# A change to a kernel

A Trainium2 kernel in Tile for eight cores. Each change is traced through the code before it is run; then its result is given, and at the end why.

## The reference

~~~python
import jax, jax.numpy as jnp
from jax import lax
import numpy as np
D_MODEL = 2048
BATCH = 1
SEQ = 256
DEPTH = 2
EPS = 1e-6
N_EVEN = (DEPTH + 1) // 2
N_ODD = DEPTH // 2
D_CONV = D_MODEL // 2
D_POOL = D_MODEL - D_CONV
CONV_WIDTH = 31
POOL_WINDOWS = (2, 4, 8, 16)
POOL_GROUPS = len(POOL_WINDOWS)
POOL_GROUP_DIM = D_POOL // POOL_GROUPS
D_IN = 2 * D_CONV + D_POOL
FOURIER_GROUPS = 8
FOURIER_GROUP_DIM = D_MODEL // FOURIER_GROUPS
D_FF = 4 * D_MODEL
PLE_DIM = 256
kernel_name = "hybrid_conv_pool_fourier_encoder"
def rms_norm(x, g):
    x32 = x.astype(jnp.float32)
    y = x32 * lax.rsqrt(jnp.mean(x32 * x32, axis=-1, keepdims=True) + EPS)
    return (y * g.astype(jnp.float32)).astype(x.dtype)
def layer_norm(x, g, b):
    x32 = x.astype(jnp.float32)
    mu = jnp.mean(x32, axis=-1, keepdims=True)
    xc = x32 - mu
    y = xc * lax.rsqrt(jnp.mean(xc * xc, axis=-1, keepdims=True) + EPS)
    return (y * g.astype(jnp.float32) + b.astype(jnp.float32)).astype(x.dtype)
def conformer_conv(u, conv_w, conv_b, ln_g, ln_b):
    a, gate = jnp.split(u, 2, axis=-1)
    v = a * jax.nn.sigmoid(gate)
    half = CONV_WIDTH // 2
    v = lax.conv_general_dilated(
        v, conv_w[:, None, :], window_strides=(1,), padding=[(half, half)],
        dimension_numbers=("NWC", "WIO", "NWC"), feature_group_count=D_CONV) + conv_b
    return jax.nn.silu(layer_norm(v, ln_g, ln_b))
def multiscale_pool(u, pool_w, pool_scale):
    b, s, _ = u.shape
    ug = u.reshape(b, s, POOL_GROUPS, POOL_GROUP_DIM)
    ug32 = ug.astype(jnp.float32)
    cs = jnp.concatenate([jnp.zeros((b, 1, POOL_GROUPS, POOL_GROUP_DIM), jnp.float32),
                          jnp.cumsum(ug32, axis=1)], axis=1)
    t = np.arange(s)
    means = []
    for gi, win in enumerate(POOL_WINDOWS):
        lo = np.clip(t - win // 2, 0, s - 1)
        hi = np.clip(t + win // 2 - 1, 0, s - 1) + 1
        cnt = (hi - lo).astype(np.float32)[None, :, None]
        csg = cs[:, :, gi]
        means.append((csg[:, hi] - csg[:, lo]) / cnt)
    mixed = (jnp.stack(means, axis=2) - ug32).astype(u.dtype)
    y = jnp.einsum("bsgc,gcd->bsgd", mixed, pool_w).reshape(b, s, D_POOL)
    return y * pool_scale
def fourier_mix(h):
    b, s, d = h.shape
    hg = h.reshape(b, s, FOURIER_GROUPS, FOURIER_GROUP_DIM).astype(jnp.float32)
    f = jnp.fft.fftn(hg, axes=(1, 3), norm="ortho").real
    return f.reshape(b, s, d).astype(h.dtype)
def setup_float32(seed: int = 0) -> dict:
    key = jax.random.key(0)
    ks = iter(jax.random.split(key, 32))
    def w(shape, fan_in):
        return jax.random.normal(next(ks), shape, jnp.float32) * (fan_in ** -0.5)
    def gain(shape):
        return 1.0 + 0.1 * jax.random.normal(next(ks), shape, jnp.float32)
    def small(shape):
        return 0.02 * jax.random.normal(next(ks), shape, jnp.float32)
    return {
        "x": jax.random.normal(next(ks), (BATCH, SEQ, D_MODEL), jnp.float32),
        "p": jax.random.normal(next(ks), (DEPTH, BATCH, SEQ, PLE_DIM), jnp.float32),
        "ev_norm": gain((N_EVEN, D_MODEL)),
        "ev_w_in": w((N_EVEN, D_MODEL, D_IN), D_MODEL),
        "ev_conv_w": w((N_EVEN, CONV_WIDTH, D_CONV), CONV_WIDTH),
        "ev_conv_b": small((N_EVEN, D_CONV)),
        "ev_ln_g": gain((N_EVEN, D_CONV)),
        "ev_ln_b": small((N_EVEN, D_CONV)),
        "ev_pool_w": w((N_EVEN, POOL_GROUPS, POOL_GROUP_DIM, POOL_GROUP_DIM), POOL_GROUP_DIM),
        "ev_pool_scale": gain((N_EVEN, D_POOL)),
        "ev_w_out": w((N_EVEN, D_CONV + D_POOL, D_MODEL), D_CONV + D_POOL),
        "od_norm": gain((N_ODD, D_MODEL)),
        "od_w_out": w((N_ODD, D_MODEL, D_MODEL), D_MODEL),
        "mlp_norm": gain((DEPTH, D_MODEL)),
        "mlp_w1": w((DEPTH, D_MODEL, D_FF), D_MODEL),
        "mlp_w2": w((DEPTH, D_FF, D_MODEL), D_FF),
        "ple_norm": gain((DEPTH, D_MODEL)),
        "ple_w_gate": w((DEPTH, D_MODEL, D_MODEL), D_MODEL),
        "ple_w_proj": w((DEPTH, PLE_DIM, D_MODEL), PLE_DIM),
        "final_norm": gain((D_MODEL,)),
    }
def reference_float32(x, p, ev_norm, ev_w_in, ev_conv_w, ev_conv_b, ev_ln_g, ev_ln_b,
              ev_pool_w, ev_pool_scale, ev_w_out, od_norm, od_w_out,
              mlp_norm, mlp_w1, mlp_w2, ple_norm, ple_w_gate, ple_w_proj, final_norm):
    for i in range(DEPTH):
        j = i // 2
        if i % 2 == 0:
            h = rms_norm(x, ev_norm[j])
            u = h @ ev_w_in[j]
            y_conv = conformer_conv(u[..., :2 * D_CONV], ev_conv_w[j], ev_conv_b[j],
                                    ev_ln_g[j], ev_ln_b[j])
            y_pool = multiscale_pool(u[..., 2 * D_CONV:], ev_pool_w[j], ev_pool_scale[j])
            x = x + jnp.concatenate([y_conv, y_pool], axis=-1) @ ev_w_out[j]
        else:
            h = rms_norm(x, od_norm[j])
            x = x + fourier_mix(h) @ od_w_out[j]
        h = rms_norm(x, mlp_norm[i])
        x = x + jnp.square(jax.nn.relu(h @ mlp_w1[i])) @ mlp_w2[i]
        g = jax.nn.sigmoid(rms_norm(x, ple_norm[i]) @ ple_w_gate[i])
        x = x + g * (p[i] @ ple_w_proj[i])
    return rms_norm(x, final_norm)
_drawn_inputs = setup_float32
def setup_float32(seed=0):
    import zlib
    import numpy as np
    out = dict(_drawn_inputs(seed))
    spreads = {}
    factors = {'ev_conv_b': 4.056, 'ev_ln_b': 7.707, 'ple_norm': 3.903}
    for name, (base, spread) in spreads.items():
        noise = np.random.default_rng([zlib.crc32(name.encode()), seed]).standard_normal(out[name].shape)
        drawn = base * np.exp(spread * noise) if base else spread * noise
        out[name] = __import__('jax').numpy.asarray(drawn.astype(out[name].dtype))
    for name, factor in factors.items():
        out[name] = (out[name] * factor).astype(out[name].dtype)
    return out
def setup_inputs():
    return {k: jnp.asarray(v).astype(jnp.bfloat16) for k, v in setup_float32(0).items()}
def reference(**inputs):
    out = reference_float32(**{k: v.astype(jnp.float32) for k, v in inputs.items()})
    return jax.tree.map(lambda v: v.astype(jnp.bfloat16), out)
~~~

## The kernel

This version passes the check below.

~~~python
import numpy as np
import concourse.bass as bass
from concourse.masks import make_identity
from concourse import mybir
A = mybir.AluOpType
F = mybir.ActivationFunctionType
X = mybir.AxisListType.X
BF = mybir.dt.bfloat16
F32 = mybir.dt.float32
ALL = ("core_a", "core_b", "hbm")
GROUPS = [list(range(8))]
EPS = 1e-6
WINDOWS = (2, 4, 8, 16)
RT = 2048 ** -0.5
def input_shard_spec():
    return {
        "x": (None, None, ALL),
        "ev_norm": (None, ALL),
        "ev_w_in": (None, ALL, None),
        "ev_conv_w": (None, None, ALL),
        "ev_conv_b": (None, ALL),
        "ev_ln_g": (None, ALL),
        "ev_ln_b": (None, ALL),
        "ev_w_out": (None, None, ALL),
        "od_norm": (None, ALL),
        "od_w_out": (None, None, ALL),
        "mlp_norm": (None, ALL),
        "mlp_w1": (None, None, ALL),
        "mlp_w2": (None, ALL, None),
        "ple_norm": (None, ALL),
        "ple_w_gate": (None, None, ALL),
        "ple_w_proj": (None, None, ALL),
        "final_norm": (ALL,),
    }
def _bands():
    t = np.arange(256)
    out = np.zeros((8, 128, 2, 2, 256), np.float32)
    for c in range(8):
        win = WINDOWS[c // 2]
        lo = np.clip(t - win // 2, 0, 255)
        hi = np.clip(t + win // 2 - 1, 0, 255) + 1
        b = ((t[:, None] >= lo[None, :]) & (t[:, None] < hi[None, :])).astype(np.float32)
        b = b / (hi - lo)[None, :].astype(np.float32) - np.eye(256, dtype=np.float32)
        out[c, :, :, 0, :] = b.reshape(2, 128, 256).transpose(1, 0, 2)
    return out
def _bf16(a):
    import ml_dtypes
    return a.astype(ml_dtypes.bfloat16)
def kernel(tc, ins, outs):
    nc = tc.nc
    out = outs[0]
    pid = nc.sync.partition_id()
    V, S, P, T = nc.vector, nc.scalar, nc.gpsimd, nc.tensor
    band = _bands()
    hi = _bf16(band[:, :, :, 0, :])
    lo = _bf16(band[:, :, :, 0, :] - hi.astype(np.float32))
    band_d = nc.inline_tensor(np.ascontiguousarray(np.stack([hi, lo], axis=3)), name="band")
    n = np.arange(256)
    ang = 2 * np.pi * np.outer(n, n) / 256
    cs, sn = np.cos(ang) / 16, np.sin(ang) / 16
    dft_np = np.concatenate([cs, sn], axis=1).reshape(2, 128, 512).transpose(1, 0, 2)
    dft_d = nc.inline_tensor(_bf16(np.ascontiguousarray(dft_np)), name="dft")
    import contextlib
    with contextlib.ExitStack() as stack:
        pool = lambda nm, **k: stack.enter_context(tc.sbuf_pool(name=nm, bufs=1, **k))
        cst = pool("cst")
        wts = pool("wts")
        com = pool("com")
        tmp = stack.enter_context(tc.sbuf_pool(name="tmp", bufs=6))
        pacc = stack.enter_context(tc.psum_pool(name="pacc", bufs=1))
        psm = stack.enter_context(tc.psum_pool(name="psm", bufs=1))
        pwm = stack.enter_context(tc.psum_pool(name="pwm", bufs=1))
        import itertools
        turn_acc, turn_sm = itertools.cycle(range(4)), itertools.cycle(range(3))
        def acc(shape, nm="acc", dt=F32):
            return pacc.tile(shape, dt, name=nm, tag=f"acc{next(turn_acc)}")
        def sm(shape, nm="sm", dt=F32):
            return psm.tile(shape, dt, name=nm, tag=f"sm{next(turn_sm)}")
        early_cm = tc.sbuf_pool(name="early", bufs=1)
        early = early_cm.__enter__()
        stack.enter_context(tc.manual_schedule(engines={mybir.EngineType.PE, mybir.EngineType.Pool, mybir.EngineType.SP, mybir.EngineType.DVE, mybir.EngineType.Activation}))
        chain = []
        held = []
        depth = [3]
        def ld(dst, src, free=False):
            i = nc.sync.dma_start(out=dst, in_=src)
            while held:
                tc.add_manual_dep(i.ins, held.pop().ins.name, mybir.DependencyInfo(mybir.DependencyClass.Sync, mybir.DependencyReason.DATA), reason="load after an exchange")
            if len(chain) >= depth[0] and not free:
                tc.add_manual_dep(i.ins, chain[-depth[0]].ins.name, mybir.DependencyInfo(mybir.DependencyClass.Sync, mybir.DependencyReason.DATA), reason="few loads in flight")
            chain.append(i)
            return i
        idb = cst.tile([128, 128], BF, name="idb")
        xt = early.tile([128, 2, 256], BF, name="xt")
        nc.sync.dma_start(out=xt[:], in_=ins["x"][0].rearrange("(t p) n -> p t n", p=128))
        rowC = early.tile([31, 128], BF, name="rowC")
        rowA = early.tile([2, 128], BF, name="rowA")
        kp = lambda ap: ap.rearrange("(k p) -> k p", p=128)
        nc.scalar.dma_start(out=rowA[:], in_=kp(ins["ev_norm"][0]))
        nc.scalar.dma_start(out=rowC[0:31], in_=ins["ev_conv_w"][0])
        win = early.tile([128, 2, 3072], BF, name="win")
        rows = early.tile([21, 128], BF, name="rows")
        LNG, LNB, ODN, MLN, PLN, PSC, CVB = 0, 1, 2, 4, 8, 12, 20
        rowsrc = [(rows[LNG:LNG + 1], ins["ev_ln_g"][:, :]), (rows[LNB:LNB + 1], ins["ev_ln_b"][:, :]),
                  (rows[ODN:ODN + 2], kp(ins["od_norm"][0])), (rows[MLN:MLN + 4], kp(ins["mlp_norm"][:, :].flatten())),
                  (rows[PLN:PLN + 4], kp(ins["ple_norm"][:, :].flatten())), (rows[PSC:PSC + 8], kp(ins["ev_pool_scale"][0])), (rows[CVB:CVB + 1], ins["ev_conv_b"][:, :])]
        for q in (4, 5, 2, 3, 0, 1):
            ld(win[:, :, q * 512:(q + 1) * 512], ins["ev_w_in"][0, :, q * 512:(q + 1) * 512].rearrange("(k p) n -> p k n", p=128), free=True)
        bnd = early.tile([128, 2, 2, 256], BF, name="bnd")
        ld(bnd[:], band_d[bass.ds(pid, 1)].rearrange("o p k h n -> p (o k) h n"), free=True)
        for dst, src in rowsrc:
            nc.sync.dma_start(out=dst, in_=src)
        RX = [com.tile([128, 2, 8, 128], BF, name=f"RX{t}") for t in range(2)]
        RR = [com.tile([128, 2, 8, 128], BF, name=f"RR{t}") for t in range(2)]
        RY = [com.tile([128, 2, 8, 128], BF, name=f"RY{t}") for t in range(2)]
        RS0 = com.tile([128, 9, 2], F32, name="RS0")
        RLN = [com.tile([128, 9, 2], F32, name=f"RLN{t}") for t in range(2)]
        def small(nm):
            return [com.tile([128, 9, 1], F32, name=f"{nm}{t}") for t in range(2)]
        RSS, RS2, RS3, RS4 = [com.tile([128, 9, 2], F32, name=f"RSA{i}") for i in range(2)], [small("RSB"), small("RSB1")], small("RSC"), small("RSD")
        flat = lambda ts: [x[:] for x in ts]
        wide = lambda tl: tl[:].rearrange("p a r n -> p (a r n)").rearrange("p (r f) -> p r f", r=8)
        shared = flat(RX + RR + RY + [RS0] + RLN + RSS + RS2[0] + RS2[1] + RS3 + RS4)
        cc = stack.enter_context(tc.collective(replica_groups=GROUPS, shared_outs=shared, sems=56))
        sems = iter(cc.sems)
        def bc(dst, src):
            sem = next(sems)
            cc.remote_dma_broadcast_einops(dst, src, remote_sem=sem, repeat="R p f -> S p R f")
            cc.wait_inc(sem, 16, acquire=[dst])
        pair = []
        def bc2(dst, src):
            pair.append((dst, next(sems) if not pair else pair[0][1]))
            cc.remote_dma_broadcast_einops(dst, src, remote_sem=pair[0][1], repeat="R p f -> S p R f")
            if len(pair) == 2:
                cc.wait_inc(pair[0][1], 32, acquire=[d for d, _ in pair])
                pair.clear()
        def a2a(dst, src):
            sem = next(sems)
            cc.remote_dma_broadcast_einops(dst, src, remote_sem=sem, rearrange="R p S f -> S p R f")
            cc.wait_inc(sem, 16, acquire=[dst])
        wz = cst.tile([128, 512], BF, name="wz")
        V.memset(wz[:], 0.0)
        make_identity(nc, idb[:])
        mhalf = cst.tile([128, 2], F32, name="mhalf")
        V.memset(mhalf[:], -0.5)
        warm = cst.tile([128, 1], F32, name="warm")
        S.activation(warm[:], mhalf[:, 0:1], F.Sigmoid)
        oneb = cst.tile([128, 256], BF, name="oneb")
        V.memset(oneb[:], 1.0)
        vp = early.tile([128, 286], BF, name="vp")
        V.memset(vp[:], 0.0)
        for x in [RS0] + RSS + RS2[0] + RS2[1] + RS3 + RS4:
            V.memset(x[:, 8], EPS)
        for x in RLN:
            V.memset(x[:, 8, 0:1], 0.0)
            V.memset(x[:, 8, 1:2], EPS)
        pw = pwm.tile([128, 512], F32, name="pw")
        def keep(n):
            for _ in range(n):
                T.matmul(pw[:], wz[:, 0:128], wz[:], start=True, stop=True)
        keep(4)
        idf = cst.tile([128, 128], F32, name="idf")
        vecC = early.tile([128, 33], F32, name="vecC")
        vec = cst.tile([128, 21], F32, name="vec")
        def col(i):
            return vec[:, i:i + 1]
        def rsqrt(dst, src):
            P.tensor_tensor(dst, src, mhalf[:, 0:src.shape[1]], A.pow)
        def diag_pair(v):
            hi = tmp.tile([128, 128], BF, name="dgh", tag="dgh")
            lo = tmp.tile([128, 128], BF, name="dgl", tag="dgl")
            V.tensor_scalar(hi[:], idb[:], v, None, A.mult)
            V.scalar_tensor_tensor(lo[:], idf[:], v, hi[:], A.mult, A.subtract)
            return hi, lo
        def spread_mm(ps, pair):
            for j in range(2):
                T.matmul(ps, oneb[:, 0:128], pair[j][:], start=(j == 0), stop=(j == 1))
        def spread(v, nm, pl=cst):
            pair = diag_pair(v)
            def rest():
                ps = sm([128, 128], "sp")
                spread_mm(ps[:], pair)
                o = pl.tile([128, 128], F32, name=nm)
                V.tensor_copy(o[:], ps[:])
                return o
            return rest
        xr = cst.tile([128, 2, 2, 128], F32, name="xr")
        pva = sm([128, 2], "pva", BF)
        T.transpose(pva[:], rowA[:], idb[0:2, 0:2])
        V.tensor_copy(vecC[:, 31:33], pva[:])
        px = [acc([128, 256], "px", BF) for k in range(2)]
        for k in range(2):
            for t in range(2):
                T.transpose(px[k][:, t * 128:(t + 1) * 128], xt[:, t, k * 128:(k + 1) * 128], idb[:])
        keep(1)
        hT = early.tile([128, 2, 256], BF, name="hT")
        S.mul(hT[:, 0], px[0][:], vecC[:, 31:32])
        V.tensor_scalar(hT[:, 1], px[1][:], vecC[:, 32:33], None, A.mult)
        xTb = early.tile([128, 2, 256], BF, name="xTb")
        for k in range(2):
            V.tensor_copy(xTb[:, k], px[k][:])
        ss0 = com.tile([128, 2], F32, name="ss0")
        sqj = early.tile([128, 2, 256], BF, name="sqj")
        for t in range(2):
            S.activation(sqj[:, t], xt[:, t], F.Square, scale=RT, accum_out=ss0[:, t:t + 1])
        bc(RS0[:, 0:8], ss0[:])
        id32 = early.tile([128, 32], BF, name="id32")
        diag = early.tile([128, 32, 32], BF, name="diag")
        def diags(e, b, n):
            e.tensor_tensor(diag[:, b:b + n], id32[:].unsqueeze(1).broadcast_to([128, n, 32]), vecC[:, b:b + n].unsqueeze(2).broadcast_to([128, n, 32]), A.mult)
        def part_T(j, nm, mid=None):
            snd = early.tile([128, 8, 256], BF, name=nm)
            for b in range(0, 8, 2):
                ps = acc([128, 2, 256], "pin")
                for i in range(2):
                    for k in range(2):
                        c0 = j * 1024 + (b + i) * 128
                        T.matmul(ps[:, i], win[:, k, c0:c0 + 128], hT[:, k], start=(k == 0), stop=(k == 1))
                last = (S.copy if b % 4 else V.tensor_copy)(snd[:, b:b + 2], ps[:])
                if mid and b == 2:
                    mid()
            return snd, last
        def gather(src, nm):
            ps = acc([128, 256], nm)
            first = None
            for r in range(8):
                i = T.matmul(ps[:], idb[:], src[:, r], start=(r == 0), stop=(r == 7))
                first = first or i
            return ps, first
        RA, RG, RP, RM = wide(RX[0]), wide(RX[1]), wide(RY[0]), wide(RY[1])
        RC = [RR[0][:, t] for t in range(2)]
        plw = early.tile([128, 8, 256], BF, name="plw")
        wout = wts.tile([128, 16, 256], BF, name="wout", tag="wo")
        w1_0 = wts.tile([128, 4, 16, 256], BF, name="w1_0", tag="bigA")
        def load_wout(h, n=4):
            ld(wout[:, n * h:n * h + n], ins["ev_w_out"][0, n * h * 128:(h + 1) * n * 128].rearrange("(k p) n -> p k n", p=128))
        def load_w1(i, w, q0, q1):
            for q in range(q0, q1):
                m, k0 = q // 4, q % 4 * 4
                ld(w[:, m, k0:k0 + 4], ins["mlp_w1"][i, k0 * 128:(k0 + 4) * 128, m * 256:m * 256 + 256].rearrange("(k p) n -> p k n", p=128))
        mx = early.tile([128, 256], BF, name="mx")
        spp = early.tile([128, 8, 2, 128], BF, name="spp")
        for h in range(2):
            for t in range(2):
                ps = acc([128, 4, 128], "pip")
                for k in range(2):
                    T.matmul(ps[:].rearrange("p s n -> p (s n)"), hT[:, k, t * 128:(t + 1) * 128], win[:, k, 2048 + h * 512:2048 + h * 512 + 512], start=(k == 0), stop=(k == 1))
                if h == 0 and t == 0:
                    pv0 = sm([128, 31], "pv0", BF)
                    T.transpose(pv0[:], rowC[:], idb[0:31, 0:31])
                    V.tensor_copy(vecC[:, 0:31], pv0[:])
                (S.copy if t else V.tensor_copy)(spp[:, 4 * h:4 * h + 4, t, :], ps[:])
                if h == 0 and t == 0:
                    V.tensor_reduce(id32[:], idb[:].rearrange("p (g c) -> p c g", g=4), X, A.max)
                    diags(V, 0, 8)
                    diags(P, 8, 4)
        a2a(RP, spp[:].rearrange("p s t n -> p s (t n)"))
        s0 = tmp.tile([128, 2], F32, name="s0", tag="s")
        V.tensor_reduce(s0[:], RS0[:].rearrange("p r f -> p f r"), X, A.add)
        r0 = cst.tile([128, 2], F32, name="r0")
        rsqrt(r0[:], s0[:])
        V.tensor_copy(idf[:], idb[:])
        sgt, last = part_T(1, "sgt")
        a2a(RG, sgt[:])
        diags(P, 24, 7)
        diags(P, 12, 4)
        pairs = [diag_pair(r0[:, 0:1])]
        sa, last = part_T(0, "sa", lambda: pairs.append(diag_pair(r0[:, 1:2])))
        a2a(RA, sa[:])
        held.append(last)
        for h in range(2):
            ld(plw[:, 4 * h:4 * h + 4], ins["ev_pool_w"][0, 2 * h:2 * h + 2].rearrange("g (k p) n -> p (g k) n", p=128))
        r0b = early.tile([128, 256], F32, name="r0b")
        pr0 = sm([128, 256], "pr0")
        for t in range(2):
            spread_mm(pr0[:, t * 128:(t + 1) * 128], pairs[t])
        S.copy(r0b[:], pr0[:])
        diags(V, 16, 8)
        pu, _ = gather(RP, "pu")
        ub = early.tile([128, 2, 128], BF, name="ub")
        for t in range(2):
            V.tensor_scalar(ub[:, t], pu[:, t * 128:(t + 1) * 128], r0[:, t:t + 1], None, A.mult)
        pg, _ = gather(RG, "pg")
        gg = early.tile([128, 256], F32, name="gg")
        sg = early.tile([128, 256], F32, name="sg")
        V.tensor_tensor(gg[:], pg[:], r0b[:], A.mult)
        S.activation(sg[:], gg[:], F.Sigmoid)
        pv = sm([128, 21], "pv", BF)
        T.transpose(pv[:], rows[:], idb[0:21, 0:21])
        V.tensor_copy(vec[:], pv[:])
        V.tensor_scalar(diag[:, 31], id32[:], col(CVB), None, A.mult)
        V.tensor_tensor(sg[:], sg[:], r0b[:], A.mult)
        pm = acc([128, 256], "pm")
        for tt in range(2):
            for h in range(2):
                T.matmul(pm[:], ub[:, tt], bnd[:, tt, h], start=(tt == 0 and h == 0), stop=(tt == 1 and h == 1))
        held.append(S.copy(mx[:], pm[:]))
        load_wout(2)
        load_wout(3)
        bc(RM, mx[:])
        pa, _ = gather(RA, "pa")
        for b, e in ((0, 144), (144, 256)):
            V.tensor_tensor(vp[:, 15 + b:15 + e], pa[:, b:e], sg[:, b:e], A.mult)
        lst = com.tile([128, 4], F32, name="lst")
        vc = early.tile([128, 2, 128], F32, name="vc")
        cps = [acc([128, 256], "pcv") for g in range(4)]
        for j in range(32):
            for g in range(4):
                s, c = slice(32 * g, 32 * g + 32), 32 * ((g + j) % 4)
                T.matmul(cps[g][c:c + 32], diag[s, j], vp[s, j:j + 256] if j < 31 else oneb[s], start=j < 4, stop=j >= 28)
        cs = early.tile([128, 4, 256], BF, name="cs")
        for t in range(2):
            for g in range(4):
                (S.copy if g < 2 else V.tensor_copy)(cs[:, g, t * 128:(t + 1) * 128], cps[g][:, t * 128:(t + 1) * 128])
        def conv(t):
            pc = sm([128, 128], "pc")
            for g in range(4):
                T.matmul(pc[:, 32 * g:32 * g + 32], cs[:, g, t * 128:(t + 1) * 128], id32[:], start=True, stop=True)
            S.activation(vc[:, t], pc[:], F.Copy, accum_out=lst[:, 2 * t:2 * t + 1])
            vs = tmp.tile([128, 128], F32, name="vs", tag="m")
            return S.activation(vs[:], pc[:], F.Square, scale=1.0 / 32, accum_out=lst[:, 2 * t + 1:2 * t + 2])
        ln = [{} for t in range(2)]
        def ln_stats(t):
            d = ln[t]
            tot = tmp.tile([128, 2], F32, name="tot", tag="s")
            V.tensor_reduce(tot[:], RLN[t][:].rearrange("p r f -> p f r"), X, A.add)
            mu2 = tmp.tile([128, 1], F32, name="mu2", tag="s")
            V.scalar_tensor_tensor(mu2[:], tot[:, 0:1], -1.0 / 1024 ** 2, tot[:, 0:1], A.mult, A.mult)
            var = tmp.tile([128, 1], F32, name="var", tag="s")
            V.tensor_scalar(var[:], mu2[:], tot[:, 1:2], EPS, A.add, A.max)
            d["var"] = var
            d["mu"] = com.tile([128, 1], F32, name=f"lmu{t}")
            V.tensor_scalar(d["mu"][:], tot[:, 0:1], 1.0 / 1024, None, A.mult)
        def ln_rs(t):
            d = ln[t]
            d["rs"] = com.tile([128, 1], F32, name=f"lrs{t}")
            rsqrt(d["rs"][:], d["var"][:])
        def ln_zn(t):
            zn = ln[t]["zn"] = tmp.tile([128, 128], F32, name="zn", tag="m")
            V.tensor_scalar(zn[:], vc[:, t], ln[t]["mu"][:], ln[t]["rs"][:], A.subtract, A.mult)
        def ln_a(t):
            pz = sm([128, 128], "pz")
            T.transpose(pz[:], ln[t]["zn"][:], idf[:])
            za = ln[t]["za"] = tmp.tile([128, 128], F32, name="za", tag="m")
            V.tensor_scalar(za[:], pz[:], col(LNG), col(LNB), A.mult, A.add)
            zs = ln[t]["zs"] = tmp.tile([128, 128], F32, name="zs", tag="m")
            S.activation(zs[:], za[:], F.Sigmoid)
        def ln_b(t):
            i = V.tensor_tensor(yc[:, t], ln[t]["za"][:], ln[t]["zs"][:], A.mult)
            bc(RC[t], yc[:, t])
            return i
        yp = early.tile([128, 8, 256], BF, name="yp")
        yc = early.tile([128, 2, 128], BF, name="yc")
        def mix(g, e, ms=(0, 1)):
            for m in ms:
                ps = acc([128, 256], "pyp")
                for k in range(2):
                    T.matmul(ps[:], plw[:, 2 * g + k, m * 128:(m + 1) * 128], RM[:, 2 * g + k], start=(k == 0), stop=(k == 1))
                if e[m] is S:
                    S.mul(yp[:, 2 * g + m], ps[:], col(PSC + 2 * g + m))
                else:
                    V.tensor_scalar(yp[:, 2 * g + m], ps[:], col(PSC + 2 * g + m), None, A.mult)
        xgA = com.tile([128, 2, 2, 128], F32, name="xgA", tag="xga")
        def xg_A(t):
            for a in range(2):
                V.tensor_scalar(xgA[:, t, a], xr[:, t, a], col(MLN + a), None, A.mult)
        ptm = cst.tile([128, 2, 2, 256], BF, name="ptm")
        prw = wts.tile([128, 2, 2, 256], BF, name="prw")
        dft = cst.tile([128, 2, 512], BF, name="dft")
        gfin = cst.tile([128, 256], BF, name="gfin")
        last_copy = [None]
        def sumsq(xtile, nm):
            sq = tmp.tile([128, 2, 128], BF, name="sq", tag="q")
            S.activation(sq[:], xtile, F.Square)
            return lambda: colsum(sq, nm)
        def colsum(sq, nm):
            ps = sm([128, 1], "pss")
            for a in range(2):
                T.matmul(ps[:], sq[:, a], oneb[:, 0:1], start=(a == 0), stop=(a == 1))
            o = com.tile([128, 1], F32, name=nm)
            last_copy[0] = V.tensor_scalar(o[:], ps[:], 1.0 / 2048, None, A.mult)
            return o
        def mean_sq(rcv):
            s = tmp.tile([128, 1], F32, name="mss", tag="s")
            V.tensor_reduce(s[:], rcv[:].rearrange("p r f -> p f r"), X, A.add)
            return s
        def norm_row(rcv, nm):
            m_ = mean_sq(rcv)
            r_ = com.tile([128, 1], F32, name=nm)
            rsqrt(r_[:], m_[:])
            return r_
        def proj_add(t, wtile, rhs_of, ks, xgs, g):
            ps = [acc([128, 128], "po") for a in range(2)]
            for kk in ks:
                for a in range(2):
                    for k in kk:
                        T.matmul(ps[a][:], wtile[:, k, a * 128:(a + 1) * 128], rhs_of(t, k), start=(k == ks[0][0]), stop=(k == ks[-1][-1]))
                    if kk is ks[-1]:
                        snd = com.tile([128, 128], BF, name=f"snd{t}{a}", tag=f"snd{t}{a}")
                        last = V.scalar_tensor_tensor(snd[:], ps[a][:], col(g + a), xgs[:, t, a], A.mult, A.add)
                        bc(RX[t][:, a], snd[:])
                        V.tensor_tensor(xr[:, t, a], xr[:, t, a], ps[a][:], A.add)
                yield None if kk is not ks[-1] else last
        def mlp(i, w1, lay, pj, g, order, parts, steps, hook, prep, finish):
            h1 = com.tile([128, 2, 8, 128], BF, name="h1", tag="h1")
            xga = com.tile([128, 2, 2, 128], F32, name="xga", tag="xga")
            sq, r2, r2b = [], [], []
            for step, (m2, t) in enumerate(order):
                ps = [acc([128, 128], "ph") for m in range(2)]
                ks = [[2 * r + a for r in range(8)] for a in range(2)] if m2 == 0 else [range(4 * c, 4 * c + 4) for c in range(4)]
                for kk in ks:
                    for m in range(2):
                        for k in kk:
                            T.matmul(ps[m][:], w1[:, m2, k, m * 128:m * 128 + 128], RX[t][:, k % 2, k // 2], start=(k == 0), stop=(k == 15))
                for m in range(2):
                    rl = tmp.tile([128, 128], F32, name="rl", tag="m")
                    S.activation(rl[:], ps[m][:], F.Relu)
                    V.scalar_tensor_tensor(h1[:, t, 2 * m2 + m], ps[m][:], 0.0, rl[:], A.max, A.mult)
                steps(step)
                if step == 0:
                    for t in range(2):
                        sq.append(tmp.tile([128, 2, 128], BF, name="sq", tag="q"))
                        S.activation(sq[t][:], xr[:, t], F.Square)
                elif step == 1:
                    ps = sm([128, 2], "pss")
                    for t in range(2):
                        for a in range(2):
                            T.matmul(ps[:, t:t + 1], sq[t][:, a], oneb[:, 0:1], start=(a == 0), stop=(a == 1))
                    o = com.tile([128, 2], F32, name=f"so{i}")
                    V.tensor_scalar(o[:], ps[:], 1.0 / 2048, None, A.mult)
                    bc(RSS[i][:, 0:8], o[:])
                elif step == 3:
                    m_ = tmp.tile([128, 2], F32, name="mss", tag="s")
                    V.tensor_reduce(m_[:], RSS[i][:].rearrange("p r f -> p f r"), X, A.add)
                    rc = tmp.tile([128, 2], F32, name="r2", tag="s")
                    V.reciprocal(rc[:], m_[:])
                    r2 = [spread(rc[:, t:t + 1], f"r2b{i}{t}") for t in range(2)]
                elif step == 4:
                    r2b = [f() for f in r2]
                elif step == 5:
                    for t in range(2):
                        for a in range(2):
                            S.mul(xga[:, t, a], xr[:, t, a], col(g + a))
            rsnd = [[com.tile([128, 8, 128], BF, name=f"rsnd{t}{a}", tag=f"rsnd{t}{a}") for a in range(2)] for t in range(2)]
            def w2_mm(ps, at, t, a, d):
                for k in range(8):
                    T.matmul(ps[:, at], lay["w2"][:, d, k, a * 128:a * 128 + 128], h1[:, t, k], start=(k == 0), stop=(k == 7))
            def w2_part(t, a, d0, mid=None):
                ps = acc([128, 4, 128], "py")
                for d in range(4):
                    if d == 2 and mid:
                        mid()
                    w2_mm(ps, d, t, a, d0 + d)
                if (t, a) == LAST:
                    return scaled(ps[:], d0, d0 + 4)
                return (S.copy if d0 else V.tensor_copy)(rsnd[t][a][:, d0:d0 + 4], ps[:])
            LAST = (1, 1)
            def scaled(ps, d0, d1):
                t, a = LAST
                return V.tensor_tensor(rsnd[t][a][:, d0:d1], ps, r2b[t][:].unsqueeze(1).broadcast_to([128, d1 - d0, 128]), A.mult)
            def w2_send(t, a):
                a2a(RR[t][:, a], rsnd[t][a][:])
            def take(t, a, eng=T):
                return taken(t, a, total(t, a, eng))
            def total(t, a, eng):
                if eng is T:
                    pr = sm([128, 128], "pr")
                    for r in range(8):
                        T.matmul(pr[:], idb[:], RR[t][:, a, r], start=(r == 0), stop=(r == 7))
                else:
                    pr = tmp.tile([128, 128], F32, name="prv", tag="m")
                    V.tensor_reduce(pr[:], RR[t][:, a].rearrange("p r n -> p n r"), X, A.add)
                return pr
            def taken(t, a, pr):
                dl = pr
                if (t, a) != LAST:
                    dl = tmp.tile([128, 128], F32, name="dl", tag="m")
                    V.tensor_tensor(dl[:], pr[:], r2b[t][:], A.mult)
                xs = com.tile([128, 128], BF, name=f"xs{t}{a}", tag=f"xs{t}{a}")
                V.scalar_tensor_tensor(xs[:], dl[:], col(g + a), xga[:, t, a], A.mult, A.add)
                bc(RY[t][:, a], xs[:])
                return lambda: V.tensor_tensor(xr[:, t, a], xr[:, t, a], dl[:], A.add)
            def gate_mm(t, a, ps, mid=None, at=4):
                for r in range(8):
                    if r == at and mid:
                        mid()
                    T.matmul(ps[:], RY[t][:, a, r], lay["gw"][:, 2 * r + a], start=(a == 0 and r == 0), stop=(a == 1 and r == 7))
            def tokens_major(t):
                src, ident, dt = (xr, idf, F32) if i else (lay["xb"], idb, BF)
                px = sm([128, 2, 128], "pxt", dt)
                for a in range(2):
                    T.transpose(px[:, a], src[:, t, a], ident[:])
                return px
            rg = [None, None]
            def pre(t):
                rg[t] = norm_row(RS2[i][t], f"rg{i}{t}")
            def send_sums(t, s):
                o = s()
                bc(RS2[i][t][:, 0:8], o[:])
                return last_copy[0]
            gs = [None, None]
            def gate_sig(t, ps):
                gs[t] = tmp.tile([128, 256], F32, name="gz", tag="l")
                S.activation(gs[t][:], ps[:], F.Sigmoid, scale=rg[t][:])
            def gate_scale(t, ps):
                if gs[t] is None:
                    gate_sig(t, ps)
                V.tensor_tensor(gs[t][:], gs[t][:], pj[:, t], A.mult)
                return gs[t]
            s_, px = [None, None], [None, None]
            rest = []
            for e in parts:
                if len(e) == 2:
                    while rest:
                        rest.pop()()
                    rest.append(take(*e, V))
                else:
                    last = w2_part(*e)
                    if e[2]:
                        w2_send(*e[:2])
                        hook(e[:2], last)
            if i:
                rest.pop()()
                early10 = total(1, 0, V)
                w2_part(1, 1, 0)
                s_[0] = sumsq(xr[:, 0], f"sy{i}0")
            else:
                rest.pop()()
                early01 = total(0, 1, V)
            psa, psb = acc([128, 3, 128], "pya"), acc([128, 1, 128], "pyb")
            for d in range(3):
                if i and d == 1:
                    send_sums(0, s_[0])
                w2_mm(psa, d, 1, 1, 4 + d)
            scaled(psa[:], 4, 7)
            w2_mm(psb, 0, 1, 1, 7)
            scaled(psb[:], 7, 8)
            w2_send(1, 1)
            if not i:
                update = taken(0, 1, early01)
                pr10 = total(1, 0, T)
                update()
                s_[0] = sumsq(xr[:, 0], f"sy{i}0")
            prep(0)
            hook("xs10", taken(1, 0, early10 if i else pr10)())
            if i:
                pre(0)
            sq1 = tmp.tile([128, 2, 128], BF, name="sq", tag="q")
            S.activation(sq1[:, 0], xr[:, 1, 0], F.Square)
            pg_ = [acc([128, 256], "pgt") for t in range(2)]
            gate_mm(0, 0, pg_[0])
            if not i:
                send_sums(0, s_[0])
            if i:
                px[0] = tokens_major(0)
                gate_mm(0, 1, pg_[0], lambda: rest.append(take(1, 1)), 5)
            else:
                rest.append(take(1, 1))
                px[0] = tokens_major(0)
                gate_mm(0, 1, pg_[0])
            rest.pop()()
            if not i:
                pre(0)
            if i:
                gz = gate_scale(0, pg_[0])
            S.activation(sq1[:, 1], xr[:, 1, 1], F.Square)
            s_[1] = lambda: colsum(sq1, f"sy{i}1")
            prep(1)
            gate_mm(1, 0, pg_[1], lambda: hook("sums1", send_sums(1, s_[1])), 6 if i else 2)
            if not i:
                gz = gate_scale(0, pg_[0])
                pre(1)
            if i:
                finish(0, px[0], gz, lambda: pre(1))
                next(turn_sm)
                px[1] = tokens_major(1)
            gate_mm(1, 1, pg_[1])
            if not i:
                px[1] = tokens_major(1)
                finish(0, px[0], gz, lambda: gate_sig(1, pg_[1]))
            finish(1, px[1], gate_scale(1, pg_[1]))
        xz = com.tile([128, 2, 2, 128], BF, name="xz")
        pT = cst.tile([128, 2, 2, 256], BF, name="pT")
        pj = [cst.tile([128, 2, 256], F32, name=f"pj{i}") for i in range(2)]
        def y_of(t, k):
            return RC[t][:, k] if k < 8 else yp[:, k - 8, t * 128:(t + 1) * 128]
        poolk, convk = list(range(8, 16)), list(range(8))
        held.append(conv(0))
        bc(RLN[0][:, 0:8], lst[:, 0:2])
        load_wout(0)
        held.append(conv(1))
        load_wout(1)
        load_w1(0, w1_0, 0, 2)
        bc(RLN[1][:, 0:8], lst[:, 2:4])
        mix(0, (V, V))
        mix(1, (S, V))
        ln_stats(0)
        ln_rs(0)
        ln_stats(1)
        ln_rs(1)
        mix(2, (S, S))
        ln_zn(0)
        mix(3, (S, S))
        po_ = [proj_add(t, wout, y_of, [poolk[:4], poolk[4:], convk], xgA, MLN) for t in range(2)]
        next(po_[0])
        ln_a(0)
        ln_zn(1)
        ln_b(0)
        V.tensor_copy(xr[:].rearrange("p t a n -> p a t n"), xTb[:].rearrange("p a (t n) -> p a t n", t=2))
        next(po_[0])
        ln_a(1)
        held.append(ln_b(1))
        load_w1(0, w1_0, 2, 4)
        next(po_[1])
        next(po_[1])
        xg_A(0)
        held.append(next(po_[0]))
        load_w1(0, w1_0, 4, 5)
        xg_A(1)
        gw0 = wts.tile([128, 16, 256], BF, name="gw0")
        lay0, lay1 = {"gw": gw0}, {}
        def load_w2(i, w):
            for d in range(8):
                for h in range(2):
                    ld(w[:, d, 4 * h:4 * h + 4], ins["mlp_w2"][i, h * 512:(h + 1) * 512, d * 256:(d + 1) * 256].rearrange("(k p) n -> p k n", p=128))
        def load_gate(i, w):
            for j in range(4):
                ld(w[:, 4 * j:4 * j + 4], ins["ple_w_gate"][i, j * 512:(j + 1) * 512].rearrange("(k p) n -> p k n", p=128))
        def second_half():
            held.append(next(po_[1]))
            early_cm.__exit__(None, None, None)
            late = pool("late")
            lay0["w2"] = late.tile([128, 8, 8, 256], BF, name="w2_0")
            lay1["w1"] = late.tile([128, 4, 16, 256], BF, name="w1_1")
            lay1["gw"] = late.tile([128, 16, 256], BF, name="gw1")
            lay1["odw"] = wts.tile([128, 16, 256], BF, name="odw", tag="wo")
            depth[0] = 4
            load_w1(0, w1_0, 5, 12)
            ld(ptm[:], ins["p"][:, 0].rearrange("i (t p) n -> p i t n", p=128))
            ld(prw[:], ins["ple_w_proj"][:, :, :].rearrange("i (k p) n -> p i k n", p=128))
            load_w1(0, w1_0, 12, 16)
            load_w2(0, lay0["w2"])
            load_gate(0, gw0)
            ld(dft[:], dft_d[:, :, :])
            load_odw(0)
        def load_odw(h):
            ld(lay1["odw"][:, 4 * h:4 * h + 4], ins["od_w_out"][0, h * 512:(h + 1) * 512].rearrange("(k p) n -> p k n", p=128))
        def hook0(at, mark):
            if at == "xs10":
                return
            held.append(mark)
            if at == (0, 0):
                load_odw(1)
                for a in range(2):
                    V.tensor_scalar(dftg[:, a, 0:256], dft[:, a, 0:256], col(ODN + a), None, A.mult)
                    V.tensor_scalar(dftg[:, a, 256:], dft[:, a, 256:], col(ODN + a), -1.0, A.mult, A.mult)
            elif at == (0, 1):
                load_odw(2)
            elif at == "sums1":
                load_odw(3)
                load_w1(1, lay1["w1"], 0, 2)
                depth[0] = 3
        def ple_t(i):
            ps = sm([128, 2, 256], "ppt", BF)
            for k in range(2):
                for t in range(2):
                    T.transpose(ps[:, k, t * 128:(t + 1) * 128], ptm[:, i, t, k * 128:(k + 1) * 128], idb[:])
            S.copy(pT[:, i], ps[:])
        def ple_p(i):
            ps = sm([128, 2, 256], "ppj")
            for t in range(2):
                for k in range(2):
                    T.matmul(ps[:, t], pT[:, i, k, t * 128:(t + 1) * 128], prw[:, i, k], start=(k == 0), stop=(k == 1))
            S.copy(pj[i][:], ps[:])
        def steps0(step):
            if step == 5:
                ple_t(0)
            elif step == 6:
                ple_p(0)
        pd = [None, None]
        drt = [com.tile([128, 512], BF, name=f"drt{t}") for t in range(2)]
        rf = [None, None]
        zc = [[com.tile([128, 256], BF, name=f"zc{t}{h}") for h in range(2)] for t in range(2)]
        xrb = lay0["xb"] = com.tile([128, 2, 2, 128], BF, name="xrb")
        dftg = cst.tile([128, 2, 512], BF, name="dftg")
        def prep0(t):
            S.copy(xrb[:, t], xr[:, t])
        gz_, pt_ = [None, None], []
        def channels(t, lhs, first):
            if first:
                pd[t] = [acc([128, 256], "pdc"), acc([128, 256], "pds")]
            for a in range(2):
                for h in range(2):
                    T.matmul(pd[t][h][:], lhs[:, t, a], dftg[:, a, h * 256:(h + 1) * 256], start=(first and a == 0), stop=(not first and a == 1))
        def finish0(t, px, gz, before_sums=None):
            gz_[t] = gz
            x2 = tmp.tile([128, 256], F32, name="x2", tag="l")
            V.tensor_tensor(x2[:], px[:].rearrange("p a n -> p (a n)"), gz_[t][:], A.add)
            if before_sums:
                before_sums()
            if t == 1:
                pt = [back(0)]
                S.copy(xz[:, 0], pt[0][:])
                channels(0, xrb, True)
            fs = tmp.tile([128, 256], F32, name="fs", tag="l")
            o = com.tile([128, 1], F32, name=f"sz{t}")
            ii = S.activation(fs[:], x2[:], F.Square, scale=RT, accum_out=o[:])
            bc(RS3[t][:, 0:8], o[:])
            if t == 0:
                return
            held.append(ii)
            load_w1(1, lay1["w1"], 2, 4)
            pt.append(back(1))
            V.tensor_copy(xz[:, 1], pt[1][:])
            rf[0] = norm_row(RS3[0], "rf0")
            channels(0, xz, False)
            channels(1, xrb, True)
            channels(1, xz, False)
            pt_.extend(pt)
            for h in range(2):
                S.copy(zc[0][h][:], pd[0][h][:])
            rf[1] = norm_row(RS3[1], "rf1")
            V.tensor_scalar(drt[0][:], dft[:, 0], rf[0][:], None, A.mult)
            S.copy(zc[1][0][:], pd[1][0][:])
            V.tensor_copy(zc[1][1][:], pd[1][1][:])
            V.tensor_scalar(drt[1][:], dft[:, 1], rf[1][:], None, A.mult)
        def back(t):
            pt = sm([128, 2, 128], "pxg")
            for a in range(2):
                T.transpose(pt[:, a], gz_[t][:, a * 128:(a + 1) * 128], idf[:])
            return pt
        second_half()
        halves = [(s // 2, s % 2) for s in range(8)]
        mlp(0, w1_0, lay0, pj[0], PLN, halves, [(0, 0, 0), (0, 1, 0), (1, 0, 0), (1, 1, 0), (0, 0, 4), (0, 1, 4), (0, 0), (1, 0, 4)], steps0, hook0, prep0, finish0)
        w2_1 = lay1["w2"] = wts.tile([128, 8, 8, 256], BF, name="w2_1", tag="bigA")
        RF = RY
        xgB = com.tile([128, 2, 2, 128], F32, name="xgB", tag="xga")
        pf = [acc([128, 128], "pf") for s in range(2)]
        def tokens_dft(ps, t, a, tt):
            for h in range(2):
                T.matmul(ps[:], zc[tt][h][:, a * 128:a * 128 + 128], drt[tt][:, h * 256 + t * 128:h * 256 + t * 128 + 128],
                         start=(tt == 0 and h == 0), stop=(tt == 1 and h == 1))
        tokens_dft(pf[0], 0, 0, 0)
        ple_t(1)
        for t in range(2):
            for a in range(2):
                if t:
                    pf.append(acc([128, 128], "pf"))
                if t or a:
                    tokens_dft(pf[-1], t, a, 0)
                tokens_dft(pf[2 * t + a], t, a, 1)
                yf = com.tile([128, 128], BF, name=f"yf{t}{a}")
                mark = (S.copy if a else V.tensor_copy)(yf[:], pf[2 * t + a][:])
                (bc2 if t else bc)(RF[t][:, a], yf[:])
        for t in range(2):
            V.tensor_tensor(xr[:, t], xr[:, t], pt_[t][:], A.add)
        ple_p(1)
        for t in range(2):
            for a in range(2):
                V.tensor_scalar(xgB[:, t, a], xr[:, t, a], col(MLN + 2 + a), None, A.mult)
        def f_of(t, k):
            return RF[t][:, k % 2, k // 2]
        for t in range(2):
            if t:
                held.append(endB)
                load_w1(1, lay1["w1"], 4, 5)
            endB, = proj_add(t, lay1["odw"], f_of, [list(range(0, 16, 2)) + list(range(1, 16, 2))], xgB, MLN + 2)
        held.append(endB)
        depth[0] = 4
        load_w1(1, lay1["w1"], 5, 16)
        ld(gfin[:], ins["final_norm"][:].unsqueeze(0).broadcast_to([128, 256]))
        load_w2(1, w2_1)
        load_gate(1, lay1["gw"])
        fin = com.tile([128, 2, 256], F32, name="fin")
        fo = com.tile([128, 2, 256], BF, name="fo")
        ost_ = wts.tile([128, 16, 256], BF, name="ost", tag="wo")
        ost = [ost_[:, 8 * t:8 * t + 8] for t in range(2)]
        r6 = [None, None]
        def store(t, b, e, parts, rows=slice(0, 128)):
            for eng, c, d in parts:
                dst, src = ost[t][rows, c:d], wide(RX[t])[rows, c:d]
                if eng is V:
                    V.tensor_scalar(dst, src, r6[t][rows], None, A.mult)
                else:
                    S.mul(dst, src, r6[t][rows])
            nc.sync.dma_start(out=out[0, t * 128 + rows.start:t * 128 + rows.stop, b * 256:e * 256].rearrange("p (r f) -> p r f", r=e - b), in_=ost[t][rows, b:e])
        def finish1(t, px, gz, mid=None):
            if t:
                r6[0] = norm_row(RS4[0], "r60")
            V.tensor_tensor(fin[:, t], px[:].rearrange("p a n -> p (a n)"), gz[:], A.add)
            fs = tmp.tile([128, 256], F32, name="fs", tag="l")
            o = com.tile([128, 1], F32, name=f"sf{t}")
            S.activation(fs[:], fin[:, t], F.Square, scale=RT, accum_out=o[:])
            bc(RS4[t][:, 0:8], o[:])
            V.tensor_tensor(fo[:, t], fin[:, t], gfin[:], A.mult)
            if mid:
                mid()
            if t == 0:
                bc(wide(RX[0]), fo[:, 0])
                return
            for h in range(2):
                bc(wide(RX[1])[64 * h:64 * h + 64], fo[64 * h:64 * h + 64, 1])
            store(0, 0, 4, [(V, 0, 4)])
            store(0, 4, 8, [(S, 7, 8), (V, 4, 7)])
            r6[1] = norm_row(RS4[1], "r61")
            for h in range(2):
                store(1, 0, 8, [(S, 6, 8), (V, 0, 6)], slice(64 * h, 64 * h + 64))
        mlp(1, lay1["w1"], lay1, pj[1], PLN + 2, halves, [(0, 0, 0), (0, 1, 0), (1, 0, 0), (0, 0, 4), (0, 1, 4), (0, 0), (1, 0, 4), (0, 1)], lambda step: None, lambda at, mark: None, lambda t: None, finish1)
~~~

## The check

Each version is built for the chip and then run in the instruction-level simulator with its race detector on. The run must end, and the outputs must be finite and agree with the reference within bounds. A version can fail by a data race, a semaphore race, a deadlock, NaN or inf, wrong values, a read of memory that it has not written, or a refusal by the build. The simulator fills memory that was never written with NaN and refuses most reads of bytes that still belong to an earlier tile. Tile gives a tile its slot at its first write; tiles of one tag take their slots in the order in which the code first writes them, while other ready work may be reordered; a deadlock over slots is found when the kernel is built.

## Change 1, to the kernel above

~~~diff
--- before.py
+++ after.py
@@ -227,7 +227,7 @@
                 i = T.matmul(ps[:], idb[:], src[:, r], start=(r == 0), stop=(r == 7))
                 first = first or i
             return ps, first
-        RA, RG, RP, RM = wide(RX[0]), wide(RX[1]), wide(RY[0]), wide(RY[1])
+        RG, RP, RM = wide(RX[1]), wide(RY[0]), wide(RY[1])
         RC = [RR[0][:, t] for t in range(2)]
         plw = early.tile([128, 8, 256], BF, name="plw")
         wout = wts.tile([128, 16, 256], BF, name="wout", tag="wo")
@@ -266,7 +266,8 @@
         diags(P, 12, 4)
         pairs = [diag_pair(r0[:, 0:1])]
         sa, last = part_T(0, "sa", lambda: pairs.append(diag_pair(r0[:, 1:2])))
-        a2a(RA, sa[:])
+        for h in range(2):
+            a2a(RX[0][:, h], sa[:, :, h * 128:(h + 1) * 128])
         held.append(last)
         for h in range(2):
             ld(plw[:, 4 * h:4 * h + 4], ins["ev_pool_w"][0, 2 * h:2 * h + 2].rearrange("g (k p) n -> p (g k) n", p=128))
@@ -290,17 +291,20 @@
         V.tensor_copy(vec[:], pv[:])
         V.tensor_scalar(diag[:, 31], id32[:], col(CVB), None, A.mult)
         V.tensor_tensor(sg[:], sg[:], r0b[:], A.mult)
-        pm = acc([128, 256], "pm")
-        for tt in range(2):
-            for h in range(2):
-                T.matmul(pm[:], ub[:, tt], bnd[:, tt, h], start=(tt == 0 and h == 0), stop=(tt == 1 and h == 1))
-        held.append(S.copy(mx[:], pm[:]))
-        load_wout(2)
-        load_wout(3)
-        bc(RM, mx[:])
-        pa, _ = gather(RA, "pa")
-        for b, e in ((0, 144), (144, 256)):
-            V.tensor_tensor(vp[:, 15 + b:15 + e], pa[:, b:e], sg[:, b:e], A.mult)
+        for h in range(2):
+            pa = acc([128, 128], "pa")
+            for r in range(8):
+                T.matmul(pa[:], idb[:], RX[0][:, h, r], start=(r == 0), stop=(r == 7))
+            if h == 0:
+                pm = acc([128, 256], "pm")
+                for tt in range(2):
+                    for q in range(2):
+                        T.matmul(pm[:], ub[:, tt], bnd[:, tt, q], start=(tt == 0 and q == 0), stop=(tt == 1 and q == 1))
+                held.append(S.copy(mx[:], pm[:]))
+                load_wout(2)
+                load_wout(3)
+                bc(RM, mx[:])
+            V.tensor_tensor(vp[:, 15 + h * 128:143 + h * 128], pa[:], sg[:, h * 128:(h + 1) * 128], A.mult)
         lst = com.tile([128, 4], F32, name="lst")
         vc = early.tile([128, 2, 128], F32, name="vc")
         cps = [acc([128, 256], "pcv") for g in range(4)]
@@ -585,15 +589,16 @@
         def y_of(t, k):
             return RC[t][:, k] if k < 8 else yp[:, k - 8, t * 128:(t + 1) * 128]
         poolk, convk = list(range(8, 16)), list(range(8))
-        held.append(conv(0))
+        V.tensor_copy(xr[:].rearrange("p t a n -> p a t n"), xTb[:].rearrange("p a (t n) -> p a t n", t=2))
+        conv(0)
         bc(RLN[0][:, 0:8], lst[:, 0:2])
         load_wout(0)
         held.append(conv(1))
         load_wout(1)
-        load_w1(0, w1_0, 0, 2)
+        load_w1(0, w1_0, 0, 3)
         bc(RLN[1][:, 0:8], lst[:, 2:4])
         mix(0, (V, V))
-        mix(1, (S, V))
+        mix(1, (S, S))
         ln_stats(0)
         ln_rs(0)
         ln_stats(1)
@@ -606,11 +611,10 @@
         ln_a(0)
         ln_zn(1)
         ln_b(0)
-        V.tensor_copy(xr[:].rearrange("p t a n -> p a t n"), xTb[:].rearrange("p a (t n) -> p a t n", t=2))
         next(po_[0])
         ln_a(1)
         held.append(ln_b(1))
-        load_w1(0, w1_0, 2, 4)
+        load_w1(0, w1_0, 3, 4)
         next(po_[1])
         next(po_[1])
         xg_A(0)
~~~

### Trace

**1. Hunks in order.**
- Hunk 1 drops the name `RA`, the wide view of `RX[0]`.
- Hunk 2 replaces one `a2a(RA, sa[:])` by two sends into `RX[0][:, 0]` and `RX[0][:, 1]`, and draws one more semaphore.
- Hunk 3 splits the `pa` gather into two [128,128] groups, puts `pm`, `mx`, `load_wout(2)`, `load_wout(3)` and `bc(RM, ...)` between them, adds one `acc` tile, and writes `vp` as 15:143 and 143:271.
- Hunk 4 moves the `xr` copy ahead of `conv(0)`, no longer holds a load on `conv(0)`, widens `load_w1` to 0..3, and gives both halves of `mix(1)` to ScalarE.
- Hunk 5 removes the old place of the `xr` copy and changes `load_w1` 2..4 to 3..4.

**2. Does any line still use `RA`?** Its two users were `a2a(RA, sa[:])` and `gather(RA, "pa")`, and both are replaced. `RSA{i}` is only a string name. `RG`, `RP` and `RM` keep their views in the new assignment. No undefined name remains.

**3. Shapes of the two sends.** `RX[0]` is [128, 2, 8, 128], so `RX[0][:, h]` is [128, 8, 128], read as p R f. The source `sa[:, :, h * 128:(h + 1) * 128]` is [128, 8, 128], read as p S f, with a step of 256 elements along S and a contiguous run of 128. The pattern "R p S f -> S p R f" therefore fits. The same destination shape appears in `a2a(RR[t][:, a], rsnd[t][a][:])`. The source's strided middle dimension stays within the partition, with 256-byte contiguous runs, so nothing steps partitions in a later dimension.

**4. Do the values match the old layout?** `part_T` writes `snd[:, b:b+2]` from `hT[:, k]`, whose free axis is 256 tokens. So `sa[:, d, n]` is the partial for destination d, token n. After the send, `RX[0][:, h, r, n]` on core d is core r's partial for token 128h + n. The new matmuls use `RX[0][:, h, r]` for r = 0, 3, 7 and the rest, with `start` at r = 0 and `stop` at r = 7. They sum the same eight partials as before.
- At h = 0, `vp` columns 15..142 take `sg` columns 0..127.
- At h = 1, `vp` columns 143..270 take `sg` columns 128..255.

Together that is 256 columns at offset 15, as before. The zero borders 0..14 and 271..285 stay from `V.memset(vp[:], 0.0)`.

**5. Does the semaphore iterator run out?** The count by hand follows.
- Start: `RS0` 1, `RP` 1, `RG` 1, the two new sends 2, `RM` 1, `RLN` 2, `RC` 2, giving 10.
- First `proj_add`: 2 × 2 = 4, giving 14.
- Each `mlp`: `RSS` 1, `w2_send` 4, `taken` 4, `send_sums` 2, so 11, and 22 for two, giving 36.
- `finish0`: 2, giving 38.
- `RF`: two `bc` plus one shared by `bc2`, giving 41.
- Second `proj_add`: 4, giving 45.
- `finish1`: `RS4` 2, `RX[0]` 1, `RX[1]` 2, giving 50.

The limit is `sems=56`, so 50 fits. Each new send has its own semaphore, waited to 16 with `acquire=[dst]`. No increment of one half can satisfy the wait of the other.

**6. Can a later remote write hit `RX[0]` while the gather still reads it?** The next writes are `bc(RX[t][:, a], snd[:])` in `proj_add`, for t = 0. A remote core computes that `snd` only after the `convk` matmuls over all eight slots of `RC[0]`. One of those slots is this core's `yc[:, 0]`. That value descends from `conv(0)`, from `cs`, and from `cps`, whose matmuls read `vp[s, j:j + 256]`. Over j = 0..30 these cover columns of both halves, and both `vp` writes read their `pa`. So both gathers have finished before this core sends `yc`. The chain closes for t = 0 on both halves, including the late h = 1 gather.

**7. PSUM slots with one more `acc`.** The rotation has four tags with one slot each, so tile n collides with tile n + 4, whatever the phase. From `pu` as 0 the new sequence is: `pu` 0, `pg` 1, `pa` 2, `pm` 3, `pa` 4, `cps` 5 to 8.
- Tile 4 needs `pu` released. Its readers are the two `ub` operations, which precede it on VectorE and wait for nothing later.
- `cps[0]` needs `pg`, read by `gg`; `cps[1]` needs `pa` of h = 0, read by the first `vp` write; `cps[2]` needs `pm`, read by the `mx` copy; `cps[3]` needs `pa` of h = 1, read by the second `vp` write.

All those readers stand before the conv loop in the code. `pu`, `pg`, the first `pa` and `pm` collide with the four tiles of `part_T(0, ...)`, each already copied to `sa`. Everything after `cps` keeps its relative order, so a pure phase shift alters no pair. Four `acc` tags, three `sm` tags and `pw` still make eight banks.

**8. Is there a cycle across engines or cores?** TensorE now does `pa` h = 0, then `pm`, then `pa` h = 1. The first waits on every core's h = 0 send, and `pm` on `ub`. The send of `RM` now comes after the arrival of the first `sa` half. Does any core's `sa` send need `RM`? No: `sa` comes from `win` and `hT`, and both sends stand earlier. Even if the wait for the first half stood on the issuing engine before the second send, every core would reach the first send without the second. VectorE has `ub`, `gg`, `diag`, `sg`, then the two `vp` writes, and none of them feeds `pm` from behind. No cycle appears.

**9. PSUM accumulation bits.** The skill page on PSUM warns that `first_mm` clears a whole bank's bits over the written quadrants. The first `pa` group closes at r = 7 before `pm` begins, and `pm` lies in another tag's bank. No open group of `pa` or `pm` shares a bank with another. VectorE reading one `pa` while TensorE writes `pm` or the other `pa` touches different banks.

**10. The moved `xr` copy.** Its source `xTb` is written by `V.tensor_copy(xTb[:, k], px[k][:])` near the start. Its readers are `xg_A` and the `xr` update in `proj_add`, both later. Nothing wrote `xr` between the old and new places, since the first `next(po_[0])` handles only `poolk[:4]` and yields before any `xr` operation. `early` is closed only in `second_half`. The value is the same.

**11. Loads and holds.** `conv(0)` still returns an instruction that is simply dropped; `load_wout(0)` then has only its `chain` dependency. Do the bytes it writes have earlier users? `wout[:, 0:4]` is read only by `convk` later. `load_w1` covers q = 0..2, then 3, then 4, then 5..11, then 12..15, so all sixteen pieces come once. `held` takes `conv(1)`, popped by `load_wout(1)`, and `ln_b(1)`, popped by q = 3. None is lost.

**12. `mix(1, (S, S))`.** `S.mul(yp[:, 2 + m], ps[:], col(PSC + 2 + m))` reads PSUM and an SBUF [128,1] scalar and writes bf16 to SBUF, as the m = 0 half already did. ScalarE may read PSUM. Columns 14 and 15 of `vec` are written by the earlier transpose copy. Both `yp` rows are produced before `poolk` reads them.

**13. Weighing.** No fault was found. The riskiest new access is the h = 1 gather of `RX[0][:, 1]`, which runs after `bc(RM, ...)` and before reuse by `snd`. It is closed by the conv matmul over `vp[s, j:j + 256]`, which every later remote write depends on. What remains unseen is how the exchange call treats a strided source. The forecast is that the version passes.

Verdict before the run: it passes the check (chance of passing: 90 in 100).

### Result

The version passed the check.

## Why change 1 passed

A near version gave wrong values:

~~~text
AssertionError: relative error 3.107876e-01 > 2e-2
assert 0.31078757797612894 < 0.02
~~~

From that version to this one:

~~~diff
--- before.py
+++ after.py
@@ -299,6 +299,6 @@
                 pm = acc([128, 256], "pm")
                 for tt in range(2):
-                    for h in range(2):
-                        T.matmul(pm[:], ub[:, tt], bnd[:, tt, h], start=(tt == 0 and h == 0), stop=(tt == 1 and h == 1))
+                    for q in range(2):
+                        T.matmul(pm[:], ub[:, tt], bnd[:, tt, q], start=(tt == 0 and q == 0), stop=(tt == 1 and q == 1))
                 held.append(S.copy(mx[:], pm[:]))
                 load_wout(2)
@@ -596,5 +596,5 @@
         held.append(conv(1))
         load_wout(1)
-        load_w1(0, w1_0, 0, 4)
+        load_w1(0, w1_0, 0, 3)
         bc(RLN[1][:, 0:8], lst[:, 2:4])
         mix(0, (V, V))
@@ -614,5 +614,6 @@
         next(po_[0])
         ln_a(1)
-        ln_b(1)
+        held.append(ln_b(1))
+        load_w1(0, w1_0, 3, 4)
         next(po_[1])
         next(po_[1])
~~~

The easiest break is the loop variable in the third hunk of the change. The block under `if h == 0:` sits inside `for h in range(2):`, and after it the same pass runs `V.tensor_tensor(vp[:, 15 + h * 128:143 + h * 128], pa[:], sg[:, h * 128:(h + 1) * 128], A.mult)`. The line `for q in range(2):` keeps `h` at 0 there. The two passes therefore write columns 15..142 and 143..270.

The near version names the inner loop `for h in range(2):`. Python leaves `h` at 1 when that loop ends, so the first pass puts token half 0's `pa`, times the gate of half 1, into columns 143..270. The second pass overwrites those columns with the right values. Columns 15..142 keep the zeros of `V.memset(vp[:], 0.0)`. The convolution then sees zeros for tokens 0..127: all memory is written and finite, which fits `relative error 3.107876e-01 > 2e-2` with no NaN. That message gives only the size of the error; the printed lines give the cause. The other two hunks between the versions change only when pieces of `w1_0` are loaded and what a load waits for; either way every piece is loaded once.

The rule comes from the code: a Python loop rebinds its variable in the enclosing function. The kernel before the change also used `h` in the `pm` loop, but there no enclosing loop used `h`; its `vp` loop ran over `b, e`.

The trace in hindsight. The forecast was right. Step 4 decided it, with columns 15..142 for h = 0 and 143..270 for h = 1, but it took `h` as still 0 after the inner block and never cited `for q in range(2)`, the line that makes this so. The near version's failure rests on that line. The recounts agree: 50 semaphores of 56, and every fourth `acc` tile reusing a tag. The doubt left in step 13, a strided source for the exchange, is settled by the pass in the simulator only; a chip run is not run.

To carry over. When a block with its own loop is moved into the body of another loop, check whether its variable rebinds the outer one before later lines of the same pass use it as an index.
